# A change to a kernel

A Trainium2 kernel in raw Bass. Each change is traced through the code before it is run; then its result is given, and at the end why.

## The inputs

From the reference program:

~~~python
D_MODEL = 1024
BATCH = 1
SEQ = 256
DEPTH = 2
GRID_W = 64
CTX_LEN = 256
HEAD_DIM = 64
MIX_WIDTH = D_MODEL
A_HEADS = MIX_WIDTH // (2 * HEAD_DIM)
A_WIDTH = A_HEADS * HEAD_DIM
DECAY_LORA = 64
ICLR_LORA = 64
GATE_LORA = 128
B_HEADS = MIX_WIDTH // (2 * HEAD_DIM)
B_KV_HEADS = 2
WINDOW = 128
BLOCK = 128
C_HEADS = MIX_WIDTH // (2 * HEAD_DIM)
NA_KH = 8
NA_KW = 16
NA_QC = 16
NA_KC = 32
D_HEADS = MIX_WIDTH // (2 * HEAD_DIM)
D_KV_HEADS = 2
D_FF = 4 * D_MODEL
ROPE_BASE = 10000.0
NORM_EPS = 1e-6
GN_EPS = 64e-5
NEG_INF = -1e30
ATTN_SCALE = HEAD_DIM ** -0.5
N_EVEN = (DEPTH + 1) // 2
N_ODD = DEPTH // 2
A_IN = 3 * A_WIDTH + 2 * DECAY_LORA + 2 * ICLR_LORA + GATE_LORA
B_IN = (B_HEADS + 2 * B_KV_HEADS) * HEAD_DIM
C_IN = 3 * C_HEADS * HEAD_DIM
D_IN = (D_HEADS + 2 * D_KV_HEADS) * HEAD_DIM
EVEN_IN = A_IN + B_IN
ODD_IN = C_IN + D_IN
DEPTH_2 = 1
NSA_HEADS = 8
NSA_KV_GROUPS = 2
NSA_GROUP = NSA_HEADS // NSA_KV_GROUPS
NSA_HEAD_DIM = 64
ROPE_THETA = 500000.0
def setup_inputs(seed=0):
    out = dict(first_inputs(seed))
    for name, value in second_inputs(seed + 1).items():
        if name != "x":
            out[name + "_2"] = value
    return out
def setup_inputs(seed=0):
    import zlib
    import numpy as np
    out = dict(_drawn_inputs(seed))
    spreads = {}
    factors = {'a_w2': 8.0,
     'a_a0': 4.377,
     'a_gn_w': 3.195,
     'a_gn_b': 6.48,
     'b_sink': 8.0,
     'd_q_gain': 8.0,
     'd_k_gain': 8.0,
     'norm_mix_w_2': 4.207,
     'cmp_pe_k_2': 64.0,
     'cmp_pe_v_2': 64.0,
     'ret_gn_w_2': 8.0,
     'norm_ffn_w_2': 13.117,
     'ffn_conv_b_2': 26.881,
     'norm_final_w_2': 7.788,
     'c_rpb': 3.006}
    for name, (base, spread) in spreads.items():
        noise = np.random.default_rng([zlib.crc32(name.encode()), seed]).standard_normal(out[name].shape)
        drawn = base * np.exp(spread * noise) if base else spread * noise
        out[name] = jnp.asarray(drawn.astype(out[name].dtype))
    for name, factor in factors.items():
        out[name] = (out[name] * factor).astype(out[name].dtype)
    return out
~~~

## The kernel

This version passes the check below. Parts that the changes do not touch are left out, as marked.

~~~python
def program(nc, I, C, out):
    import math
    import concourse.bass as bass
    from concourse import mybir
    from contextlib import ExitStack
    F32, F32R = mybir.dt.float32, mybir.dt.float32r
    ALU = mybir.AluOpType
    ACT = mybir.ActivationFunctionType
    AX = mybir.AxisListType
    MUL, ADD, SUB, MAX = ALU.mult, ALU.add, ALU.subtract, ALU.max
    ctx = ExitStack()
    AREA = 53200
    WIN = []
    with ExitStack() as under:
        for i in range(AREA // 2048):
            WIN.append(under.enter_context(nc.sbuf_tensor(f"window{i}", [128, 2048], F32R)))
    arena = ctx.enter_context(nc.sbuf_tensor("arena", [128, AREA], F32))
    extra = ctx.enter_context(nc.sbuf_tensor("extra", [128, 3584], F32))
# ... lines 19 to 26 left out
        def add(self, fn, after=(), compute=True, place=None):
# ... lines 28 to 42 left out
        def last(self):
            return None if self.tail is None else (self, self.tail)
    PE, VE, SC, GP, SP = Queue("pe", False), Queue("ve", True), Queue("sc", True), Queue("gp", True), Queue("sp", False)
    ENG = [PE, VE, SC, GP]
    def done():
        return [q.last() for q in ENG if q.last() is not None]
    def barrier():
        t = done()
        for q in ENG:
            q.owed = [x for x in t if x[0] is not q] + q.owed
    n_sem = [0]
    def new_sem():
        n_sem[0] += 1
        return ctx.enter_context(nc.semaphore(f"s_d{n_sem[0]}"))
    def load(q, pairs, after=()):
        s = new_sem()
        for i, (dst, src) in enumerate(pairs):
            q.add(lambda e, dst=dst, src=src: e.dma_start(dst, src).then_inc(s, 16) and None,
                  after if i == 0 else (), compute=False)
        return ("dma", s, 16 * len(pairs))
    top = [0]
    def sb(*shape):
        n = 1
        for x in shape:
            n *= x
        a = arena[:, top[0]:top[0] + n]
        top[0] += n
        assert top[0] <= AREA, top[0]
        if len(shape) == 2:
            a = a.rearrange("p (a b) -> p a b", a=shape[0])
        elif len(shape) == 3:
            a = a.rearrange("p (a b c) -> p a b c", a=shape[0], b=shape[1])
        return a
    def sb_aligned(*shape):
        top[0] = (top[0] + 2047) // 2048 * 2048
        return sb(*shape)
    def rr(a, dt=None):
        c = a.offset % AREA
        span = sum((n - 1) * step for step, n in list(a.ap)[1:])
        assert c // 2048 == (c + span) // 2048 < len(WIN), (c, span)
        w = WIN[c // 2048][:, :]
        if dt is not None:
            w = w.bitcast(dt)
        ap = [list(x) for x in a.ap]
        ap[0][0] = w.ap[0][0]
        return bass.AP(tensor=w.tensor, offset=(a.offset // AREA) * 2048 + c % 2048, ap=ap)
    class Pair:
        def __init__(self, hi, lo):
            self.hi, self.lo = hi, lo
    idle = [(b, ()) for b in banks]
    def take():
        assert idle, "no bank"
        return idle.pop(0)
    def give(b, *t):
        idle.append((b, t))
    def mm(o, l, r, start=True, stop=True, after=(), skip=False):
        return PE.add(lambda e: e.matmul(o, l, r, start=start, stop=stop, skip_group_check=skip), after)
    def tr(o, i, idn, after=()):
        return PE.add(lambda e: e.transpose(o, i, idn), after)
    def act(o, i, f, after=(), **k):
        return SC.add(lambda e: e.activation(o, i, f, **k), after)
    def tt(o, a, b, op, after=(), q=VE):
        return q.add(lambda e: e.tensor_tensor(o, a, b, op), after)
    def ts(o, a, s1, s2, op0, op1=None, after=(), q=VE):
        if op1 is None:
            return q.add(lambda e: e.tensor_scalar(o, a, s1, None, op0), after)
        return q.add(lambda e: e.tensor_scalar(o, a, s1, s2, op0, op1), after)
    def stt(o, a, s, b, op0, op1, after=(), q=VE):
        return q.add(lambda e: e.scalar_tensor_tensor(out=o, in0=a, scalar=s, in1=b, op0=op0, op1=op1), after)
    def cp(o, i, after=(), q=VE):
        if q is SC:
            return act(o, i, ACT.Copy, after)
        return q.add(lambda e: e.tensor_copy(o, i), after)
    def recip(o, i, after=()):
        return VE.add(lambda e: e.reciprocal(o, i), after)
    def rmax(o, i, after=()):
        return VE.add(lambda e: e.tensor_reduce(o, i, AX.X, MAX), after)
    def zero(o, after=(), q=GP, v=0.0):
        return q.add(lambda e: e.memset(o, v), after)
    flip = [0]
    def ev(o, i, after=()):
        flip[0] ^= 1
        return cp(o, i, after, SC if flip[0] else VE)
    def split(raw, hi, lo, after, q=None):
        t = act(rr(hi), raw, ACT.Copy, after)
        return tt(rr(lo), raw, rr(hi, F32), SUB, [t], q=q or VE)
    xt_at = top[0]
    XT, XH = sb(8, 512), sb(8, 512)
    X = Pair(XH, XT)
# ... lines 132 to 134 left out
    HIGH = [sb(2048) for _ in range(3)]
# ... lines 136 to 139 left out
    GB = sb(2, 1024)
    VC = sb(512)
    MOD = [sb(48, 2), sb(48, 2)]
    DER = sb(8, 8, 2)
# ... lines 144 to 146 left out
    SV = sb(8, 32)
    arow, arow_free = [sb(256), sb(256)], [None, None]
    sel = sb(2)
    tiny = sb(64)
    ident = sb(128)
    bones = sb(128)
    JUNK = extra[:, 2560:3584]
    ring_sem = [new_sem() for _ in range(NSLOT)]
# ... lines 155 to 160 left out
    def wload(parts):
        s = live[ring_at[0] % len(live)]
        ring_at[0] += 1
        for i, (dst, src) in enumerate(parts(RING[s])):
            SP.add(lambda e, dst=dst, src=src, s=s: e.dma_start(dst, src).then_inc(ring_sem[s], 16) and None,
# ... lines 166 to 168 left out
        w.i, w.ap, w.tok, w.high = s, RING[s], ("dma", ring_sem[s], ring_n[s]), None
        return w
    def wfree(w, t):
        ring_free[w.i] = (t,)
        if w.high is not None:
            high_free[w.high] = (t,)
# ... lines 175 to 179 left out
        raw, hi = w.ap[:, 0:n], HIGH[i][:, 0:n]
        sc, ve = early[0] or (None, None)
# ... lines 182 to 184 left out
        w.high, w.tok = i, t
        return hi
    def cols(W, c0, n, k0=0, nk=8, whole=False):
        src = W[k0 * 128:(k0 + nk) * 128, c0:c0 + n].rearrange("(k p) f -> p k f", p=128)
        w = wload(lambda r: [(r[:, 0:nk * n].rearrange("p (k f) -> p k f", k=nk), src)])
        w.v = w.ap[:, 0:nk * n].rearrange("p (k f) -> p k f", k=nk)
        if whole:
            early[0] = (SC.ops[-1], VE.ops[-1]) if VE.ops else None
        else:
            w.v = Pair(part_ways(w, nk * n).rearrange("p (k f) -> p k f", k=nk), w.v)
        w.nk = nk
        return w
    def cols_of(W, pieces, nk=8):
        tot = sum(n for _, n in pieces)
        def parts(r):
# ... lines 200 to 210 left out
    def mm3(o, l, r, start, stop, after=()):
# ... lines 212 to 214 left out
    def fm(w, f0, x, n, after=()):
        b, free = take()
        for k in range(w.nk):
            t = mm3(b[:, 0:n], [a[:, k, f0:f0 + 128] for a in (w.v.hi, w.v.lo)], [a[:, k, 0:n] for a in (x.hi, x.lo)],
                    k == 0, k == w.nk - 1, [w.tok, *free, *after] if k == 0 else ())
        return b, t
    def tm(w, f0, nf, x, tok, after=()):
        b, free = take()
        s = slice(tok * 128, tok * 128 + 128)
        for k in range(w.nk):
            t = mm3(b[:, 0:nf], [a[:, k, s] for a in (x.hi, x.lo)], [a[:, k, f0:f0 + nf] for a in (w.v.hi, w.v.lo)],
                    k == 0, k == w.nk - 1, [w.tok, *free, *after] if k == 0 else ())
        return b, t
    def by_tokens(w, f0, x, ntok, tmp):
        b, t = fm(w, f0, x, ntok * 128)
        t = cp(tmp[:, 0:ntok * 128], b[:, 0:ntok * 128], [t], SC)
        give(b, t)
        b, free = take()
# ... lines 233 to 243 stand in the diff
    def vec(name, ap):
        nonlocal row
        n = ap.shape[0]
        place[name] = (row, n)
        done_ = 0
        while done_ < n:
            m = min(n - done_, 128 - row % 128)
            pairs.append((VR[row // 128][row % 128:row % 128 + m, :], ap[done_:done_ + m, :]))
            row += m
            done_ += m
    def rows(ap):
# ... lines 255 to 263 stand in the diff
        vec(g, I[g][0].rearrange("d (n q) -> (d n) q", q=128))
    vec("a_r_k", I["a_r_k"][0].rearrange("(n a) q -> n (a q)", a=2))
    for g in ("norm_mix_w_2", "norm_ffn_w_2", "ffn_conv_b_2"):
        vec(g, rows(I[g][0]))
    vec("norm_final_w_2", rows(I["norm_final_w_2"]))
# ... lines 269 to 272 left out
    for g in ("d_q_gain", "d_k_gain"):
        place[g] = (row, 1)
        for a in range(2):
            pairs.append((VR[row // 128][row % 128:row % 128 + 1, a * 64:a * 64 + 64], I[g]))
# ... lines 277 to 295 stand in the diff
            b, free = take()
            for k in range(8):
                q = 32 * (k % 4)
                t = mm(b[q:q + 32, 0:256], SV[:, k, :], w.v[:, k, :], k < 4, k >= 4, [w.tok, t_sv, *free] if k == 0 else ())
# ... lines 300 to 307 left out
            bias = col("b_ada" + str(i), 2 * s, 2).unsqueeze(2).to_broadcast([128, 2, 2])
            t = tt(MOD[i][:, 2 * s:2 * s + 2, :], b[:, 0:4].rearrange("p (a s) -> p a s", s=2), bias, ADD, [t])
            give(b, t)
            yield t
    def run(*gens):
        gens = list(gens)
        while gens:
# ... lines 315 to 321 stand in the diff
                going.append(gens.pop(0))
# ... lines 323 to 335 stand in the diff
            for j in range(4):
                t = mm(b[:, j * 128:j * 128 + 128], vecs(half * 4 + j).to_broadcast([128, 128]), ident,
                       after=[*after, *free] if j == 0 else ())
            t = ev(dst[:, half * 512:half * 512 + 512], b[:, :], [t])
            give(b, t)
        return t
# ... lines 342 to 349 left out
    def rstd_of(x, n, eps, k, junk, after=()):
# ... lines 351 to 355 left out
    def turn(src, ntok, dst, gain=None, shift=None, after=(), nf=8):
        for k in range(ntok):
            for q in range(0, nf, 4):
# ... lines 359 to 362 left out
                hi, lo = [a[:, q:q + 4, k * 128:k * 128 + 128] for a in (dst.hi, dst.lo)]
# ... lines 364 to 380 left out
    def normed(k, gain, shift, before=None, after=()):
        t = before(k) if before else None
        yield
        t = act(JUNK, H[:, k, :], ACT.Square, [t, *after], accum_out=RS[:, k, 0:1])
        yield
        t = ts(RS[:, k, 1:2], RS[:, k, 0:1], 1.0 / 1024, 1e-6, MUL, ADD, [t])
        t = act(RS[:, k, 1:2], RS[:, k, 1:2], ACT.Sqrt, [t])
# ... lines 388 to 412 stand in the diff
        return [VE.last()]
    def residual(O, after=()):
        def add(k):
            t = VE.add(lambda e: e.tensor_reduce(RS[:, k, 0:1], SSQ[:, k, :], AX.X, ADD), [SC.last()])
# ... lines 417 to 421 left out
    def out_proj(parts, x, ntok, O, after, ready=None, add=False, gate=False):
        for c in range(4):
            bs = [take() for _ in range(ntok)]
            at, tot = 0, sum(p[2] for p in parts)
            for W, k0, nk in parts:
                w = cols(W, c * 256, 256, k0, nk)
                for k in range(nk):
                    for m_ in range(ntok):
                        b, free = bs[m_]
                        s = slice(m_ * 128, m_ * 128 + 128)
                        dep = [w.tok, *free, *after] if k == 0 else []
# ... lines 433 to 453 left out
    def ffn(i, ntok, xr):
# ... lines 455 to 457 left out
        O = sb(ntok, 1024)
        W = I["w_ff2"][i]
        gate = gate_cols(i, "g_post_ff", 5)
        for part in range(32 // nt):
            ready, later = [], []
# ... lines 463 to 487 left out
    def attend(items, after):
        NP, NT = 4, 3
        P = [GB.rearrange("p a b -> p (a b)")[:, i * 512:i * 512 + 512] for i in range(NP)]
# ... lines 491 to 493 left out
        ready, obank = {}, [None]
# ... lines 495 to 521 left out
        def second(i):
            it = items[i]
            b, free = take()
            for x, (c0, kw, _) in enumerate(it["kts"]):
                t = tr(b[0:kw, x * 128:x * 128 + 128], P[i % NP][:, c0:c0 + kw], ident,
                       [ready[i], *free] if x == 0 else ())
            p_free[i % NP] = (t,)
            nk = len(it["kts"])
            kw = max(k for _, k, _ in it["kts"])
            t = act(PT[i % NT][0:kw, 0:nk * 128], b[0:kw, 0:nk * 128], ACT.Copy, [t, *pt_free[i % NT], *(after if i < NT else ())])
            give(b, t)
            ready[i] = t
        def third(i):
# ... lines 535 to 539 left out
            for x, (c0, kw, v) in enumerate(it["kts"]):
                t = mm(b[po:po + 64, oc:oc + 128], v, PT[i % NT][0:kw, x * 128:x * 128 + 128],
                       it["begin"] and x == 0, it["end"] and x == len(it["kts"]) - 1,
                       [ready[i], *free] if x == 0 else ())
            pt_free[i % NT] = (t,)
# ... lines 545 to 557 stand in the diff
        t = mm(b[:, 0:n], R, x, after=[*after, *free])
        t1 = tt(tmp, b[:, 0:n], sin, MUL, [t])
        give(b, t1)
        tt(x, x, cos, MUL)
        for i, o in enumerate(outs or ()):
            s = slice(64 * i, 64 * i + 64)
            t = tt(o[s], x[s], tmp[s], ADD)
        return t if outs else tt(x, x, tmp, ADD)
    def head_sums(x, sq, n, after, scale=None):
        k = {} if scale is None else {"scale": scale}
        t = act(sq, x, ACT.Square, after, **k)
        b, free = take()
        t = mm(b[:, 0:n], bones, sq, after=[t, *free])
        return b, t
    stores = []
    at_x = lambda i: (lambda f, s: DER[:, i, f, s:s + 1], lambda f, s: MOD[i][:, f, s:s + 1])
    tiles = [normed(k, *at_x(0), after=[t_h]) for k in range(4)]
    for n in range(3):
# ... lines 576 to 581 stand in the diff
    m_layer = top[0]
    OT = sb_aligned(8, 512)
    m_out = top[0]
    pA = sb(15, 512)
    m_b = top[0]
    qB, qZ = sb(4, 256), sb(8, 512)
# ... lines 588 to 593 left out
    t_z = zero(qZ, done())
    t_c = load(SC, [(Rx, C["Rax"]), (cosx, C["cosax"]), (sinx, C["sinax"]), (wmask, C["wmask"]),
# ... lines 596 to 598 left out
    W = I["w_in_even"][0]
    xb = xr
    def a_proj():
        for j in range(15):
            if j % 2 == 0:
                w = cols(W, j * 128, min(256, 1920 - j * 128))
            b, t = fm(w, (j % 2) * 128, X, 512)
            if j % 2 or j == 14:
                wfree(w, t)
            o = pA[:, j, :].rearrange("p (s t) -> p s t", s=2)
            i = b[:, :].rearrange("p (s t) -> p s t", s=2)
            t = act(pA[:, j, :], b[:, :], ACT.Identity, [t], scale=mu0[:, j:j + 1])
            stt(o[:, :, 1:256], i[:, :, 0:255], col("a_mu_prev", j), o[:, :, 1:256], MUL, ADD, [t])
            t = stt(o[:, :, 0:255], i[:, :, 1:256], col("a_mu_next", j), o[:, :, 0:255], MUL, ADD)
            give(b, t)
            yield
# ... lines 615 to 628 left out
        t1 = ev(kB[:, g, :], b[:, :], [t])
# ... lines 630 to 634 left out
    t1 = ev(vB, b[:, :].rearrange("p (k f) -> p k f", k=4), [t])
    give(b, t1)
    b, free = take()
# ... lines 638 to 642 left out
    t = cp(snkb, b[:, 0:8], [t])
    give(b, t)
    tmp = sb(256)
    def b_rotate():
# ... lines 647 to 659 stand in the diff
            po, g = 64 * (h % 2), h // 4
            for qt in range(2):
                q = qZ[:, h, qt * 128:qt * 128 + 128]
                items.append(dict(
# ... lines 664 to 667 left out
        for h in (2 * pair, 2 * pair + 1):
            po, g = 64 * (h % 2), h // 4
            for qt in range(2):
                q = qZ[:, h, 256 + qt * 128:256 + qt * 128 + 128]
                items.append(dict(
                    n=256, mms=[(q, kB[:, g, 256:512], 0, 256)],
# ... lines 674 to 680 stand in the diff
    NCH = 4
    del live[1:]
    spare = [(xt_at, xt_at + 8192), (ring_top - 6144, high_top), (h_at, h_at + 4096), (gb_at, gb_at + 2048)]
    def sp(*shape):
# ... lines 685 to 687 left out
        for i, (a0, a1) in enumerate(spare):
# ... lines 689 to 696 left out
    for _ in range(4):
        z = Slot()
        z.P, z.Q, z.T, z.TT, z.LT, z.LK, z.MB, z.MK = [sp(NCH, 128) for _ in range(8)]
        zero(z.P, done())
        z.free = [zero(z.Q)]
# ... lines 702 to 712 left out
    tri, lvl = sp(2, 2, 128), sp(2, 6, 64)
# ... lines 714 to 716 left out
    t_c = load(SC, [(w2s, I["a_w2"][0].rearrange("d l c -> (d l) c")), (a2s, I["a_a2"][0].rearrange("d l c -> (d l) c")),
# ... lines 718 to 722 left out
    v4 = lambda b: b[:, :].rearrange("p (c t) -> p c t", t=128)
    twice = lambda a: a.unsqueeze(2).to_broadcast([128, NCH, 2, 64])
    two = lambda a: a.rearrange("p c (h t) -> p c h t", h=2)
    HV = [(0, 64), (64, 128)]
    def product(l, r, after):
        b, free = take()
        l, r = (x if isinstance(x, list) else [x] for x in (l, r))
        for c in range(NCH):
            for i in range(len(l)):
                t = mm(b[:, c * 128:c * 128 + 128], l[i](c), r[i](c), i == 0, i == len(l) - 1,
                       [*after, *free] if c == 0 and i == 0 else ())
        return b, t
    def turned(src, dst, after):
        b, free = take()
# ... lines 737 to 745 left out
    at_ = lambda m: (lambda c: m[:, c, :])
    def unit(z, p, d, half, prepared):
        ar, be, ka, Vbd, PN = AR[p % 2], BE[p % 2], KA[p % 2], VB[p % 2], PNs[p]
        c0 = half * NCH
        w0, w1 = c0 * 64, c0 * 64 + 256
        arv = ar[d].rearrange("p a (c t) -> p c a t", t=64)[:, c0:c0 + NCH]
        bev, kav, vv = (a[:, c0:c0 + NCH, :] for a in (c8(be[d]), c8(ka[d]), Vbd))
        for h0, h1 in HV:
            cp(z.P[h0:h1, :, h0:h1], bev[h0:h1], [*z.free, *prepared], SC)
# ... lines 755 to 771 stand in the diff
        tt(two(z.TT), two(z.LT), lm(1 - d, 0), MUL)
        t = tt(z.TT, idc, z.TT, SUB)
        yield
        for l in range(1, 6):
# ... lines 776 to 781 left out
            b2, t2 = product(at_(z.P), at_(z.TT), [t])
            if l < 5:
                t1 = tt(z.T, z.T, v4(b), SUB, [t1])
                give(b, t1)
# ... lines 786 to 792 stand in the diff
        yield
        b, t3 = product(at_(z.TT), at_(z.LT), [t2])
        t3 = act(z.P, v4(b), ACT.Copy, [t3], scale=-1.0)
        give(b, t3)
# ... lines 797 to 820 left out
        z.free = [t]
# ... lines 822 to 878 left out
        b, free = take()
# ... lines 880 to 887 left out
        dep = finished
        yacc, tmp = OT[:, p, :], pA[:, p, :]
# ... lines 890 to 912 left out
        b, free = take()
# ... lines 914 to 926 left out
        b, free = take()
# ... lines 928 to 950 left out
    barrier()
# ... lines 952 to 954 left out
    was = done()
    t_h = load_h(was)
    top[0] = m_out
    OP = Pair(sb_aligned(8, 512), OT)
    early[0] = (SC.ops[-1], VE.ops[-1])
    gate_rows(gate, 2, was)
    ready = [[split(OT[:, k, :], OP.hi[:, k, :], OT[:, k, :], was)] for k in range(8)]
    O = sb(4, 1024)
    out_proj([(I["w_out"][0], 0, 8)], OP, 4, O, (), ready, gate=True)
    add = residual(O, [t_h])
    gains(0, "g_pre_ff", 4, 1)
    ff_x = lambda i, d: (lambda f, s: DER[:, d, f, s:s + 1], lambda f, s: MOD[i][:, 24 + f, s:s + 1])
    xr = norm_turn(4, *ff_x(0, 1), add, [t_h, *was])
    barrier()
    top[0] = m_layer
    O = ffn(0, 4, xr)
    gains(1, "g_pre_mix", 1, 2)
    xr = norm_turn(4, lambda f, s: DER[:, 2, f, s:s + 1], lambda f, s: MOD[1][:, f, s:s + 1], residual(O), [PE.last()])
    barrier()
    top[0] = m_layer
    OT = sb_aligned(8, 256)
    m_c = top[0]
    Rx, cosx, sinx, cmask, flipm = sb(128), sb(256), sb(256), sb(256), sb(128)
    t_c = load(SC, [(Rx, C["Rax"]), (cosx, C["cosax"]), (sinx, C["sinax"]), (cmask, C["cmask"]), (flipm, C["flip"])], done())
    bias = sb(2, 8, 256)
    rp = I["c_rpb"]
    pairs = []
# ... lines 982 to 990 left out
    qD, qZ, kD, vD = sb(4, 256), sb(8, 256), sb(2, 512), sb(4, 128)
    zero(qC, done())
    t_z = zero(qZ)
    W = I["w_in_odd"][0]
# ... lines 995 to 1005 left out
        t1 = ev(kD[:, g, :], b[:, :], [t])
# ... lines 1007 to 1011 left out
    t1 = ev(vD, b[:, :].rearrange("p (k f) -> p k f", k=4), [t])
# ... lines 1013 to 1044 left out
    TMP, SQ = [sb(512) for _ in range(2)], [sb(512) for _ in range(2)]
    qg = sb(1)
    ts(qg, col("d_q_gain"), 0.125, None, MUL)
    def d_rotate(n_):
        tmp, sq = TMP[n_], SQ[n_]
        start, was = done(), ()
        for x, n, g, o in ([(qD[:, j, :], 256, qg, [qZ[:, 2 * j, :], qZ[:, 2 * j + 1, :]]) for j in range(4)] +
                           [(kD[:, j, :], 512, col("d_k_gain"), None) for j in range(2)])[n_::2]:
            b, t = head_sums(x, sq[:, 0:n], n, start)
            yield
            t = ts(tmp[:, 0:n], b[:, 0:n], 1.0 / 64, 1e-6, MUL, ADD, [t, *was])
            give(b, t)
            t = act(tmp[:, 0:n], tmp[:, 0:n], ACT.Sqrt, [t])
# ... lines 1058 to 1063 stand in the diff
    items = []
    for kind in "CD":
        for pair in range(4):
            for h in (2 * pair, 2 * pair + 1):
                po, g = 64 * (h % 2), h // 4
                for qt in range(2):
# ... lines 1070 to 1076 left out
                    dst = OT[:, (0 if kind == "C" else 4) + pair, :]
# ... lines 1078 to 1080 left out
    barrier()
    top[0] = m_c
    OP = Pair(sb_aligned(8, 256), OT)
    gate_rows(gate_cols(1, "g_post_mix", 2), 1, done())
    ready = []
    for k in range(0, 8, 2):
        ready += [[split(OT[:, k:k + 2, :], OP.hi[:, k:k + 2, :], OT[:, k:k + 2, :], ())]] * 2
    O = sb(2, 1024)
    out_proj([(I["w_out"][1], 0, 8)], OP, 2, O, (), ready, gate=True)
    gains(1, "g_pre_ff", 4, 3)
    xr = norm_turn(2, *ff_x(1, 3), residual(O), [PE.last()])
    barrier()
    top[0] = m_layer
    O = ffn(1, 2, xr)
    xr = norm_turn(2, lambda f, s: col("norm_mix_w_2", f), None, residual(O), [PE.last()])
# ... lines 1096 to 1115 stand in the diff
                    (w2v, I["cmp_w2_v_2"][0].rearrange("(t p) d -> p t d", p=128))], done())
    q, qZ = sb(4, 256), sb(8, 256)
    t_z = zero(qZ, done())
# ... lines 1119 to 1125 stand in the diff
        give(b, t)
    kv = {}
    for nm, c0 in (("kc", 512), ("vc", 640), ("ks", 768), ("kw", 1024)):
        kv[nm] = sb(2, 256)
# ... lines 1130 to 1139 left out
        t1 = ev(vsw[:, k, :], b[:, 0:256], [t])
        give(b, t1)
    wfree(w, t)
    gt = sb(2, 24)
    w = cols(W, 1280, 128)
    b, t = by_tokens(w, 0, X, 2, GB[:, 0, :])
    wfree(w, t)
# ... lines 1147 to 1194 stand in the diff
            po, g = 64 * (h % 2), h // 4
            for qt in range(2):
                s = slice(qt * 128, qt * 128 + 128)
                ql = qZ[:, h, s]
                n = 128 * (qt + 1)
                base = dict(po=po, oc=qt * 128, open=False, close=None, begin=False, end=False)
                items.append({**base, "n": 15, "mms": [(ql, kcT[:, g * 15:g * 15 + 15], 0, 15), (ident, cm[:, qt, 0:15], 0, 15)],
                              "m01": c01[:, qt, 0:15], "gate": gt[:, qt, 3 * h:3 * h + 1], "kts": [(0, 15, vcm[0:15, g, :])],
                              "begin": True, "open": h % 2 == 0 and qt == 0})
                for bi, (kn, vo) in enumerate((("ks", 0), ("kw", 128))):
                    items.append({**base, "n": n, "mms": [(ql, kv[kn][:, g, 0:n], 0, n), (ident, caus, n - 128, n)],
# ... lines 1206 to 1212 stand in the diff
            w = cols(Wb, c * 256, 256, 0, nk)
            for k in range(nk):
                for m_ in range(2):
                    b, free = bs[m_]
# ... lines 1217 to 1219 left out
            for m_ in range(2):
                g = ga[:, m_, g0 + c * 256:g0 + c * 256 + 256]
                z = Z[:, m_, c * 256:c * 256 + 256]
                if add:
                    t1 = tt(g, bs[m_][0][:, 0:256], g, MUL, [t])
                    tt(z, z, g, ADD)
# ... lines 1226 to 1273 stand in the diff
            if i == 0:
                t1 = mm(b[:, 0:256], s[:, 0:128], v(0), after=[t, *free])
# ... lines 1276 to 1300 stand in the diff
            b, t = tm(w, 0, 256, zT, m_, r)
            t1 = tt(H[:, m_, c * 256:c * 256 + 256], H[:, m_, c * 256:c * 256 + 256], b[:, 0:256], ADD, [t])
            give(b, t1)
        wfree(w, t)
    barrier()
    top[0] = m_layer
    xr = norm_turn(2, lambda f, s: col("norm_ffn_w_2", f), None, None, done())
    aT = Pair(sb_aligned(24, 256), sb(24, 256))
    U = [sb(256) for _ in range(4)]
    u_free, ready, later = [()] * 4, [], []
# ... lines 1311 to 1317 left out
    W = I["w_ffn_up_2"][0]
    first_w = done()
# ... lines 1320 to 1339 left out
    W = I["w_ffn_down_2"][0]
    O = sb(2, 1024)
    out_proj([(W, 0, 8), (W, 8, 8), (W, 16, 6)], aT, 2, O, (), ready)
    gw, junk, fin = sb(1024), sb(1024), sb(2, 1024)
# ... lines 1344 to 1350 left out
    for q_ in ENG + [SP]:
        if q_.chain:
            prev = None
            for op in q_.ops:
                if op.compute:
                    if prev is not None:
                        op.waits.append((q_, prev))
# ... lines 1358 to 1434 left out
    L = np.zeros((128, 2, 6, 64))
# ... lines 1436 to 1445 left out
    dec = np.zeros((128, 4, 384))
# ... lines 1447 to 1464 left out
    arrays, I, C = {}, {}, {}
# ... lines 1466 to 1468 left out
        I[name] = nc.dram_tensor("in_" + name, a.shape, mybir.dt.float32, kind="ExternalInput").ap()
    for name, a in tables().items():
        arrays["t_" + name] = a
        C[name] = nc.dram_tensor("t_" + name, a.shape, mybir.dt.float32, kind="ExternalInput").ap()
# ... lines 1473 to 1476 left out
~~~

## The check

Each version is built for the chip and then run in the instruction-level simulator with its race detector on. The run must end, and the outputs must be finite and agree with the reference within bounds. A version can fail by a data race, a semaphore race, a deadlock, NaN or inf, wrong values, a read of memory that it has not written, or a refusal by the build. The simulator fills memory that was never written with NaN and refuses most reads of bytes that still belong to an earlier tile.

## Change 1, to the kernel above

~~~diff
--- before.py
+++ after.py
@@ -233,11 +233,10 @@
         for k in range(ntok):
             t = tr(b[:, k * 128:k * 128 + 128], tmp[:, k * 128:k * 128 + 128], ident, [t, *free] if k == 0 else ())
         return b, t
-    t_id = load(SC, [(ident, C["ident"]), (bones, C["bones"]), (sel, C["sel"])])
+    t_id = load(SC, [(ident, C["ident"])])
     def load_h(after=()):
         return load(SC, [(H[:, 0:2, :], I["x"][0].rearrange("(t p) d -> p t d", p=128)),
                          (H[:, 2:4, :], I["ctx"][0].rearrange("(t p) d -> p t d", p=128))], after)
-    t_h = load_h()
     mark = top[0]
     VR = [sb(128) for _ in range(4)]
     place, row, pairs = {}, 0, []
@@ -255,9 +254,13 @@
         return ap.rearrange("(n q) -> n q", q=128)
     vec("c", rows(I["c"][0]))
     vec("c_ctx", rows(I["c_ctx"]))
-    for i in range(2):
-        for g in ("g_pre_mix", "g_post_mix", "g_pre_ff", "g_post_ff", "b_ada"):
-            vec(g + str(i), rows(I[g][i]))
+    t_v0 = load(SC, pairs + [(sel, C["sel"])])
+    pairs = []
+    for g in ("b_ada", "g_pre_mix", "g_post_mix", "g_pre_ff", "g_post_ff"):
+        r, n = row, I[g].shape[1] // 128
+        vec(g, I[g].rearrange("i (n q) -> (i n) q", q=128))
+        for i in range(2):
+            place[g + str(i)] = (r + i * n, n)
     for g in ("a_mu_prev", "a_mu_next", "a_k_k", "a_k_a", "a_gn_w", "a_gn_b"):
         vec(g, rows(I[g][0]))
     for g in ("a_w0", "a_a0"):
@@ -277,19 +280,24 @@
         row += 1
     assert row <= 512
     t_v = load(SC, pairs)
+    t_h = load_h()
+    t_bones = load(SC, [(bones, C["bones"])])
+    b, free = take()
+    t = tr(b[:, 0:16], VR[0][0:16, :], ident[0:16, 0:16], [t_v0, t_id, *free])
+    t0 = cp(VC[:, 0:16], b[:, 0:16], [t])
+    give(b, t0)
+    def col(name, j=0, n=1):
+        r = place[name][0]
+        return VC[:, r + j:r + j + n]
+    act(SV[:, :, 0], col("c", 0, 8), ACT.Silu, [t0, zero(SV, q=VE)])
+    t_sv = act(SV[:, :, 1], col("c_ctx", 0, 8), ACT.Silu)
     b, free = take()
     for i in range(4):
         n = min(128, row - i * 128)
-        t = tr(b[:, i * 128:i * 128 + n], VR[i][0:n, :], ident[0:n, 0:n], [t_v, t_id, *free] if i == 0 else ())
-    t = cp(VC[:, 0:row], b[:, 0:row], [t])
+        t = tr(b[:, i * 128:i * 128 + n], VR[i][0:n, :], ident[0:n, 0:n], [t_v, *free] if i == 0 else ())
+    t = cp(VC[:, 16:row], b[:, 16:row], [t])
     give(b, t)
-    def col(name, j=0, n=1):
-        r = place[name][0]
-        return VC[:, r + j:r + j + n]
-    t = act(SV[:, :, 0], col("c", 0, 8), ACT.Silu, [t, zero(SV)])
-    t_sv = act(SV[:, :, 1], col("c_ctx", 0, 8), ACT.Silu)
-    barrier()
-    top[0] = mark
+    t_vc = t
     def modulation(i, f0=0, f1=24):
         for s in range(f0, f1):
             w = cols(I["w_ada"][i], s * 256, 256, whole=True)
@@ -315,7 +323,7 @@
             for g in list(gens):
                 if next(g, done) is done:
                     gens.remove(g)
-    def staggered(gens):
+    def staggered_(gens):
         going, gens = [], list(gens)
         while gens or going:
             if gens:
@@ -323,13 +331,17 @@
             for g in list(going):
                 if next(g, done) is done:
                     going.remove(g)
+            yield
+    def staggered(gens):
+        run(staggered_(gens))
     def by(n, g):
         for i, x in enumerate(g):
             if i % n == n - 1:
                 yield x
+    gain_made = []
     def gains(i, g, part, d):
-        return stt(DER[:, d, :, :], MOD[i][:, part * 8:part * 8 + 8, :], 1.0,
-                   col(g + str(i), 0, 8).unsqueeze(2).to_broadcast([128, 8, 2]), ADD, MUL)
+        gain_made[:] = [stt(DER[:, d, :, :], MOD[i][:, part * 8:part * 8 + 8, :], 1.0,
+                            col(g + str(i), 0, 8).unsqueeze(2).to_broadcast([128, 8, 2]), ADD, MUL)]
     def spread(vecs, dst, after=()):
         for half in range(2):
             b, free = take()
@@ -388,25 +400,28 @@
         t = recip(RS[:, k, 2:3], RS[:, k, 1:2], [t])
         t = ts(DIAG[:, k, :], ident, RS[:, k, 2:3], None, MUL, None, after)
         yield
-        s = 0 if k < 2 else 1
+        s, made = 0 if k < 2 else 1, []
         for q in (0, 4):
             b, free = take()
             for j in range(4):
                 tp = mm(b[:, j * 128:j * 128 + 128], H[:, k, (q + j) * 128:(q + j) * 128 + 128], DIAG[:, k, :],
                         after=[t, *free] if j == 0 else ())
-            hi, lo = [a[:, q:q + 4, k * 128:k * 128 + 128] for a in (X.hi, X.lo)]
             for j in range(4):
                 o, i, g = X.lo[:, q + j, k * 128:k * 128 + 128], b[:, j * 128:j * 128 + 128], gain(q + j, s)
                 if q:
-                    t1 = act(o, i, ACT.Identity, [tp, *after], scale=g, bias=shift(q + j, s) if shift else 0.0)
+                    t1 = act(o, i, ACT.Identity, [tp, *after, *gain_made], scale=g, bias=shift(q + j, s) if shift else 0.0)
                 elif shift:
                     t1 = ts(o, i, g, shift(q + j, s), MUL, ADD, [tp, *after])
                 else:
                     t1 = ts(o, i, g, None, MUL, None, [tp, *after])
             give(b, t1)
-            if q == 0:
-                yield
-            split(lo, hi, lo, [t1])
+            made.append(t1)
+        yield
+        parts = [[a[:, q:q + 4, k * 128:k * 128 + 128] for a in (X.lo, X.hi)] for q in (0, 4)]
+        th = [act(rr(hi), lo, ACT.Copy, [t]) for (lo, hi), t in zip(parts, made)]
+        yield
+        for (lo, hi), t in zip(parts, th):
+            tt(rr(lo), lo, rr(hi, F32), SUB, [t])
         yield
     def norm_turn(ntok, gain, shift, before=None, after=()):
         staggered(normed(k, gain, shift, before, after) for k in range(ntok))
@@ -545,13 +560,13 @@
             if it["close"] is not None:
                 tv = cp(it["close"], b[:, 0:256], [t])
                 give(b, tv)
-        for i in range(len(items) + 3):
+        for i in range(len(items) + 4):
             if i < len(items):
                 first(i)
-            if 0 <= i - 2 < len(items):
-                second(i - 2)
             if 0 <= i - 3 < len(items):
-                third(i - 3)
+                second(i - 3)
+            if 0 <= i - 4 < len(items):
+                third(i - 4)
             yield
     def rotate(x, n, R, cos, sin, tmp, after, outs=None):
         b, free = take()
@@ -576,6 +591,7 @@
         for g in tiles:
             next(g)
     run(modulation(0, 0, 8))
+    top[0] = mark
     gains(0, "g_pre_mix", 1, 0)
     staggered(tiles)
     xr = [VE.last()]
@@ -647,13 +663,11 @@
         t = [t_c, *done()]
         for j in range(4):
             rotate(qB[:, j, :], 256, Rx, cosx, sinx, tmp, t, [qZ[:, 2 * j + i, 0:256] for i in range(2)])
-            t = [VE.last()]
             yield
         for g in range(2):
             rotate(kB[:, g, 0:256], 256, Rx, cosx, sinx, tmp, t)
-            t = [VE.last()]
-            yield
-        yield from attend(items, [VE.last()])
+            yield
+        yield from by(3, attend(items, [VE.last()]))
     items = []
     for pair in range(4):
         for h in (2 * pair, 2 * pair + 1):
@@ -674,7 +688,7 @@
                     sink=snkb[:, h:h + 1], po=po, oc=qt * 128, begin=True, end=True,
                     kts=[(k * 128, 128, vB[:, 2 + k, g * 64:g * 64 + 64]) for k in range(2)],
                     open=h % 2 == 0 and qt == 0, close=OT[:, 4 + pair, 256:512] if h % 2 and qt else None))
-    run(a_proj(), by(3, b_rotate()))
+    run(a_proj(), b_rotate())
     barrier()
     top[0] = m_b
     CH0 = math.exp(-0.5)
@@ -755,17 +769,22 @@
             cp(z.Q[h0:h1, :, h0:h1], kav[h0:h1], [*z.free, *prepared], GP)
         dep = [SC.last(), GP.last(), *prepared, *z.free]
         yield
-        for src, L, M in ((z.P, z.LT, z.MB), (z.Q, z.LK, z.MK)):
-            b, t = product(at_(src), at_(arv), dep)
-            tt(two(L), twice(v4(b)[:, :, 0:64]), two(tri[:, d, 0:1, :].to_broadcast([128, NCH, 128])), MUL, [t, t_c])
-            t1 = tt(two(M), twice(v4(b)[:, :, 64:128]), two(tri[:, d, 1:2, :].to_broadcast([128, NCH, 128])), MUL)
-            give(b, t1)
+        b, t = product(at_(z.P), at_(arv), dep)
+        tl = tt(two(z.LT), twice(v4(b)[:, :, 0:64]), two(tri[:, d, 0:1, :].to_broadcast([128, NCH, 128])), MUL, [t, t_c])
+        b2, t2 = product(at_(z.Q), at_(arv), dep)
+        t = cp(two(z.MB), twice(v4(b)[:, :, 64:128]), [tl], SC)
+        give(b, t)
+        cp(two(z.LK), twice(v4(b2)[:, :, 0:64]), [t2], SC)
+        t2 = cp(two(z.MK), twice(v4(b2)[:, :, 64:128]), (), SC)
+        give(b2, t2)
+        for m, i in ((z.LK, 0), (z.MB, 1), (z.MK, 1)):
+            tm_ = tt(two(m), two(m), two(tri[:, d, i:i + 1, :].to_broadcast([128, NCH, 128])), MUL, [t2, t_c], q=GP)
         yield
         lm = lambda d_, l: lvl[:, d_, l, :].unsqueeze(1).unsqueeze(1).to_broadcast([128, NCH, 2, 64])
         idc = ident.unsqueeze(1).to_broadcast([128, NCH, 128])
         b, free = take()
         for c in range(NCH):
-            t = tr(b[:, c * 128:c * 128 + 128], z.LT[:, c, :], ident, [VE.last(), *free] if c == 0 else ())
+            t = tr(b[:, c * 128:c * 128 + 128], z.LT[:, c, :], ident, [tl, *free] if c == 0 else ())
         tt(two(z.T), two(v4(b)), lm(d, 0), MUL, [t])
         give(b, VE.last())
         tt(z.T, idc, z.T, SUB)
@@ -786,7 +805,7 @@
             t = tt(z.TT, z.TT, v4(b2), SUB, [t2])
             give(b2, t)
             yield
-        b, t1 = product(at_(z.LK), at_(vv), [t])
+        b, t1 = product(at_(z.LK), at_(vv), [t, tm_])
         t1 = cp(z.Q, v4(b), [t1], SC)
         give(b, t1)
         t2 = turned(ar[d][:, 0, w0:w1], z.LT, [t])
@@ -1058,6 +1077,7 @@
             yield
             recip(tmp[:, 0:n], tmp[:, 0:n], [t])
             t = stt(x, x, g, tmp[:, 0:n], MUL, MUL)
+            yield
             rotate(x[:, 0:256], 256, Rx, cosx, sinx, tmp[:, 0:256], [t_c, t], o)
             yield
     run(c_proj(), d_rotate(0), d_rotate(1))
@@ -1096,20 +1116,14 @@
     barrier()
     top[0] = m_layer
     W = I["w_in_2"][0]
-    Z = sb(2, 1024)
+    oN, oNh = sb_aligned(4, 256), sb(4, 256)
     ga = sb(2, 2048)
+    qr, kr, vr, gr = sb(4, 256), sb(4, 256), sb(2, 1024), sb(2, 1024)
+    Rr, cosr, sinr, tmpr = sb(128), sb(256), sb(256), sb(256)
     m_n = top[0]
-    first_w = done()
-    for j in range(8):
-        w = cols(W, 4376 + j * 256, 256)
-        for k in range(2):
-            b, t = tm(w, 0, 256, X, k, first_w if j == 0 else ())
-            t1 = act(ga[:, k, j * 256:j * 256 + 256], b[:, 0:256], ACT.Sigmoid, [t])
-            give(b, t1)
-        wfree(w, t)
-    oN, oNh = sb_aligned(4, 256), sb(4, 256)
     Rn, cosn, sinn, caus, cm, c01 = sb(128), sb(256), sb(256), sb(128), sb(2, 16), sb(2, 16)
     w2k, w2v = sb(2, 128), sb(2, 64)
+    t_r = load(SC, [(Rr, C["Rret"]), (cosr, C["cosret"]), (sinr, C["sinret"])], done())
     t_c = load(SC, [(Rn, C["Rnsa"]), (cosn, C["cosnsa"]), (sinn, C["sinnsa"]), (caus, C["caus"]), (cm, C["cmpm"]), (c01, C["cmp01"]),
                     (w2k[:, :, 0:64], I["cmp_w2_k_2"][0].rearrange("(t p) d -> p t d", p=128)),
                     (w2k[:, :, 64:128], I["cmp_w2_k_2"][0].rearrange("(t p) d -> p t d", p=128)),
@@ -1119,7 +1133,7 @@
     for j in range(4):
         if j % 2 == 0:
             w = cols(W, j * 128, 256)
-        b, t = fm(w, (j % 2) * 128, X, 256)
+        b, t = fm(w, (j % 2) * 128, X, 256, xr)
         if j % 2:
             wfree(w, t)
         t = ts(q[:, j, :], b[:, 0:256], 0.125, None, MUL, None, [t])
@@ -1147,48 +1161,53 @@
     t1 = act(gt, b[:, 0:256].rearrange("p (k f) -> p k f", k=2)[:, :, 0:24], ACT.Sigmoid, [t])
     give(b, t1)
     tmp = sb(256)
-    t = [t_c, *done()]
-    for x, o in [(q[:, j, :], [qZ[:, 2 * j, :], qZ[:, 2 * j + 1, :]]) for j in range(4)] + \
-            [(kv[n_][:, g, :], None) for n_ in ("ks", "kw") for g in range(2)]:
-        rotate(x, 256, Rn, cosn, sinn, tmp, t, o)
-        t = [VE.last()]
     blk = sb(16, 2, 15)
     hid, hidT = sb(256), sb(2, 30)
     kcT, vcm = sb(30), sb(2, 64)
-    for nm, pe, w1 in (("kc", "cmp_pe_k_2", "cmp_w1_k_2"), ("vc", "cmp_pe_v_2", "cmp_w1_v_2")):
-        dep = done()
-        for h in range(2):
-            v = kv[nm][:, h, :].rearrange("p (c s) -> p s c", s=16)
-            for par in range(2):
-                s = slice(par * 64, par * 64 + 64)
-                for e_ in range(2):
-                    tt(blk[s, e_ * 8:e_ * 8 + 8, h, :], v[s, par::2, e_:e_ + 15],
-                       col(pe, e_ * 8, 8)[s].unsqueeze(2).to_broadcast([64, 8, 15]), ADD, dep)
-        b, free = take()
-        for half in range(2):
-            w = cols(I[w1][0], 0, 256, half * 8, 8, whole=True)
-            for k in range(8):
-                t = mm(b[0:30, 0:256], blk[:, half * 8 + k, :, :], w.v[:, k, :], half == 0 and k == 0, half == 1 and k == 7,
-                       [w.tok, VE.last(), *free] if k == 0 else ())
-            wfree(w, t)
-        t = act(hid[0:30, :], b[0:30, 0:256], ACT.Gelu_apprx_tanh, [t])
-        give(b, t)
-        b, free = take()
-        for k in range(2):
-            t = tr(b[:, k * 32:k * 32 + 30], hid[0:30, k * 128:k * 128 + 128], ident[0:30, 0:30], [t, *free])
-        t = cp(hidT, b[:, 0:64].rearrange("p (k c) -> p k c", k=2)[:, :, 0:30], [t])
-        give(b, t)
-        b, free = take()
-        if nm == "kc":
+    def n_prepare():
+        t = [t_c, t_z, *done()]
+        for x, o in [(q[:, j, :], [qZ[:, 2 * j, :], qZ[:, 2 * j + 1, :]]) for j in range(4)] + \
+                [(kv[n_][:, g, :], None) for n_ in ("ks", "kw") for g in range(2)]:
+            rotate(x, 256, Rn, cosn, sinn, tmp, t, o)
+            yield
+        for nm, pe, w1 in (("kc", "cmp_pe_k_2", "cmp_w1_k_2"), ("vc", "cmp_pe_v_2", "cmp_w1_v_2")):
+            dep = [SC.last(), VE.last()]
+            for h in range(2):
+                v = kv[nm][:, h, :].rearrange("p (c s) -> p s c", s=16)
+                for par in range(2):
+                    s = slice(par * 64, par * 64 + 64)
+                    for e_ in range(2):
+                        tt(blk[s, e_ * 8:e_ * 8 + 8, h, :], v[s, par::2, e_:e_ + 15],
+                           col(pe, e_ * 8, 8)[s].unsqueeze(2).to_broadcast([64, 8, 15]), ADD, dep)
+            b, free = take()
+            for half in range(2):
+                w = cols(I[w1][0], 0, 256, half * 8, 8, whole=True)
+                for k in range(8):
+                    t = mm(b[0:30, 0:256], blk[:, half * 8 + k, :, :], w.v[:, k, :], half == 0 and k == 0, half == 1 and k == 7,
+                           [w.tok, VE.last(), *free] if k == 0 else ())
+                wfree(w, t)
+                yield
+            t = act(hid[0:30, :], b[0:30, 0:256], ACT.Gelu_apprx_tanh, [t])
+            give(b, t)
+            yield
+            b, free = take()
             for k in range(2):
-                t = mm(b[:, 0:30], w2k[:, k, :], hidT[:, k, :], k == 0, k == 1, [t, t_c, *free])
-            t = cp(kcT, b[:, 0:30], [t])
-        else:
-            for h in range(2):
+                t = tr(b[:, k * 32:k * 32 + 30], hid[0:30, k * 128:k * 128 + 128], ident[0:30, 0:30], [t, *free])
+            t = cp(hidT, b[:, 0:64].rearrange("p (k c) -> p k c", k=2)[:, :, 0:30], [t])
+            give(b, t)
+            yield
+            b, free = take()
+            if nm == "kc":
                 for k in range(2):
-                    t = mm(b[0:15, h * 64:h * 64 + 64], hidT[:, k, h * 15:h * 15 + 15], w2v[:, k, :], k == 0, k == 1, [t, t_c, *free])
-            t = cp(vcm[0:15], b[0:15, 0:128].rearrange("p (h d) -> p h d", h=2), [t])
-        give(b, t)
+                    t = mm(b[:, 0:30], w2k[:, k, :], hidT[:, k, :], k == 0, k == 1, [t, t_c, *free])
+                t = cp(kcT, b[:, 0:30], [t])
+            else:
+                for h in range(2):
+                    for k in range(2):
+                        t = mm(b[0:15, h * 64:h * 64 + 64], hidT[:, k, h * 15:h * 15 + 15], w2v[:, k, :], k == 0, k == 1, [t, t_c, *free])
+                t = cp(vcm[0:15], b[0:15, 0:128].rearrange("p (h d) -> p h d", h=2), [t])
+            give(b, t)
+        yield from attend(items, [VE.last(), GP.last()])
     items = []
     for pair in range(4):
         for h in (2 * pair, 2 * pair + 1):
@@ -1206,7 +1225,32 @@
                                   "gate": gt[:, qt, 3 * h + 1 + bi:3 * h + 2 + bi],
                                   "kts": [(k * 128, 128, vsw[:, k, vo + g * 64:vo + g * 64 + 64]) for k in range(qt + 1)],
                                   "end": bi == 1, "close": oN[:, pair, :] if bi == 1 and h % 2 and qt else None})
-    run(attend(items, done()))
+    def r_proj():
+        for dst, c0, sc in ((qr, 1304, 1.0), (kr, 1816, 128 ** -0.5)):
+            for j in range(4):
+                if j % 2 == 0:
+                    w = cols(W, c0 + j * 128, 256)
+                b, t = fm(w, (j % 2) * 128, X, 256)
+                if j % 2:
+                    wfree(w, t)
+                t = ts(dst[:, j, :], b[:, 0:256], sc, None, MUL, None, [t])
+                give(b, t)
+                yield
+        turns = iter([qr[:, j, :] for j in range(4)] + [kr[:, j, :] for j in range(4)])
+        ready = [t_r, t]
+        for dst, c0, n in ((vr, 2328, 4), (gr, 3352, 4), (ga, 4376, 8)):
+            for j in range(n):
+                w = cols(W, c0 + j * 256, 256)
+                for k in range(2):
+                    b, t = tm(w, 0, 256, X, k)
+                    t1 = ev(dst[:, k, j * 256:j * 256 + 256], b[:, 0:256], [t])
+                    give(b, t1)
+                    if k:
+                        wfree(w, t)
+                        for x in [x for _, x in zip(range(1), turns)]:
+                            rotate(x, 256, Rr, cosr, sinr, tmpr, ready)
+                    yield
+    run(n_prepare(), r_proj())
     def branch(Wb, x, nk, g0, add, after):
         for c in range(4):
             bs = [take() for _ in range(2)]
@@ -1226,48 +1270,27 @@
                 else:
                     t1 = tt(z, bs[m_][0][:, 0:256], g, MUL, [t])
                 give(bs[m_][0], t1)
-    t = split(oN, oNh, oN, done())
-    branch(I["w_nsa_branch_2"][0], Pair(oNh, oN), 4, 0, False, [t])
+            yield
     barrier()
     top[0] = m_n
-    Rr, cosr, sinr = sb(128), sb(256), sb(256)
-    dec = sb(4, 384)
-    gw = sb(1024)
-    t_c = load(SC, [(Rr, C["Rret"]), (cosr, C["cosret"]), (sinr, C["sinret"]), (dec, C["dec"])], done())
-    spread(lambda k: col("ret_gn_w_2", k), gw, done())
-    qr, kr, vr, gr = sb(4, 256), sb(4, 256), sb(2, 1024), sb(2, 1024)
-    for dst, c0, sc in ((qr, 1304, 1.0), (kr, 1816, 128 ** -0.5)):
-        for j in range(4):
-            if j % 2 == 0:
-                w = cols(W, c0 + j * 128, 256)
-            b, t = fm(w, (j % 2) * 128, X, 256)
-            if j % 2:
-                wfree(w, t)
-            t = ts(dst[:, j, :], b[:, 0:256], sc, None, MUL, None, [t, *done()])
-            give(b, t)
-    for dst, c0, f in ((vr, 2328, ACT.Copy), (gr, 3352, ACT.Silu)):
-        for j in range(4):
-            w = cols(W, c0 + j * 256, 256)
-            for k in range(2):
-                b, t = tm(w, 0, 256, X, k)
-                t1 = act(dst[:, k, j * 256:j * 256 + 256], b[:, 0:256], f, [t])
-                give(b, t1)
-            wfree(w, t)
-    tmp = sb(256)
-    t = [t_c, *done()]
-    for x in [qr[:, j, :] for j in range(4)] + [kr[:, j, :] for j in range(4)]:
-        rotate(x, 256, Rr, cosr, sinr, tmp, t)
-        t = [VE.last()]
-    ST = [sb(384) for _ in range(2)]
-    oR, junk = sb(2, 1024), sb(256)
-    st_free = [(), ()]
-    for h in range(4):
-        s = ST[h % 2]
+    Z = sb(2, 1024)
+    dec, gw = sb(4, 384), sb(1024)
+    t_c = load(SC, [(dec, C["dec"])], done())
+    was = done()
+    t_n = split(oN, oNh, oN, ())
+    act(ga, ga, ACT.Sigmoid)
+    t_g = act(gr, gr, ACT.Silu)
+    ST = [sb(384) for _ in range(4)]
+    oR = sb(2, 1024)
+    a0, a1, a2 = tiny[:, 0:8], tiny[:, 8:16], tiny[:, 16:24]
+    def retention(h):
+        s = ST[h]
         b, free = take()
-        mm(b[:, 0:256], kr[:, h, 0:128], qr[:, h, :], after=[*done(), *free])
+        mm(b[:, 0:256], kr[:, h, 0:128], qr[:, h, :], after=[*was, *free])
         t = mm(b[:, 256:384], kr[:, h, 128:256], qr[:, h, 128:256])
-        t = tt(s, b[:, 0:384], dec[:, h, :], MUL, [t, t_c, *st_free[h % 2]])
-        give(b, t)
+        t = tt(s, b[:, 0:384], dec[:, h, :], MUL, [t, t_c])
+        give(b, t)
+        yield
         for i in range(2):
             b, free = take()
             v = lambda k: vr[:, k, h * 256:h * 256 + 256]
@@ -1276,25 +1299,46 @@
             else:
                 mm(b[:, 0:256], s[:, 128:256], v(0), True, False, [t, *free])
                 t1 = mm(b[:, 0:256], s[:, 256:384], v(1), False, True)
-                st_free[h % 2] = (t1,)
-            o = oR[:, i, h * 256:h * 256 + 256]
-            k0 = 4 * (2 * h + i)
-            a0, a1, a2 = [tiny[:, k0 + x:k0 + x + 1] for x in range(3)]
-            t1 = act(o, b[:, 0:256], ACT.Copy, [t1], accum_out=a0)
+            o, c = oR[:, i, h * 256:h * 256 + 256], 4 * i + h
+            t1 = act(o, b[:, 0:256], ACT.Copy, [t1], accum_out=a0[:, c:c + 1])
             give(b, t1)
-            ts(a0, a0, -1.0 / 256, None, MUL, None, [t1])
-            t1 = ts(o, o, a0, None, ADD)
-            t1 = act(junk, o, ACT.Square, [t1], accum_out=a1)
-            t1 = ts(a1, a1, 1.0 / 256, 1e-6, MUL, ADD, [t1])
-            t1 = act(a1, a1, ACT.Sqrt, [t1])
-            recip(a2, a1, [t1])
-            stt(o, o, a2, gw[:, h * 256:h * 256 + 256], MUL, MUL)
-            tt(o, o, gr[:, i, h * 256:h * 256 + 256], MUL)
+            ts(a0[:, c:c + 1], a0[:, c:c + 1], -1.0 / 256, None, MUL, None, [t1])
+            t1 = ts(o, o, a0[:, c:c + 1], None, ADD)
+            yield
+            act(JUNK[:, 0:256], o, ACT.Square, [t1], accum_out=a1[:, c:c + 1])
+        yield
+    run(branch(I["w_nsa_branch_2"][0], Pair(oNh, oN), 4, 0, False, [t_n, t_g]), staggered_(retention(h) for h in range(4)))
+    spread(lambda k: col("ret_gn_w_2", k), gw, was)
+    t = ts(a1, a1, 1.0 / 256, 1e-6, MUL, ADD, [SC.last()])
+    t = act(a1, a1, ACT.Sqrt, [t])
+    recip(a2, a1, [t])
     oT = Pair(*[XH[:, i:i + 4, :].rearrange("p a (b c) -> p (a b) c", b=2) for i in (0, 4)])
-    r = turn(oR, 2, oT, after=done())
-    branch(I["w_ret_branch_2"][0], oT, 8, 1024, True, r)
+    for i in range(2):
+        for h in range(4):
+            o, c = oR[:, i, h * 256:h * 256 + 256], 4 * i + h
+            t = stt(o, o, a2[:, c:c + 1], gw[:, h * 256:h * 256 + 256], MUL, MUL, [SC.last()] if c == 0 else ())
+            t = tt(o, o, gr[:, i, h * 256:h * 256 + 256], MUL, [t], q=GP)
+        for q in (0, 4):
+            b, free = take()
+            for j in range(4):
+                t1 = tr(b[:, j * 128:j * 128 + 128], oR[:, i, (q + j) * 128:(q + j) * 128 + 128], ident, [t, *free] if j == 0 else ())
+            hi, lo = [a[:, q:q + 4, i * 128:i * 128 + 128] for a in (oT.hi, oT.lo)]
+            give(b, split(b[:, :].rearrange("p (a c) -> p a c", a=4), hi, lo, [t1]))
+    r = [VE.last()]
     zT = Pair(*[XT[:, i:i + 4, :].rearrange("p a (b c) -> p (a b) c", b=2) for i in (0, 4)])
-    r = turn(Z, 2, zT, after=done())
+    def z_turn(c):
+        b, free = take()
+        for j in range(2):
+            for k in range(2):
+                t = tr(b[:, (2 * j + k) * 128:(2 * j + k) * 128 + 128], Z[:, k, c * 256 + j * 128:c * 256 + j * 128 + 128],
+                       ident, [VE.last(), *free] if j + k == 0 else ())
+        hi, lo = [a[:, 2 * c:2 * c + 2, :].rearrange("p a b -> p (a b)") for a in (zT.hi, zT.lo)]
+        give(b, split(b[:, :], hi, lo, [t]))
+        return [VE.last()]
+    for c, _ in enumerate(branch(I["w_ret_branch_2"][0], oT, 8, 1024, True, r)):
+        if c:
+            z_turn(c - 1)
+    r = z_turn(3)
     for c in range(4):
         w = cols(I["w_mix_out_2"][0], c * 256, 256)
         for m_ in range(2):
~~~

### Trace

1. The hunks in order.
- Loads: `t_id` shrinks to `ident`. `sel` moves to `t_v0`. `bones` gets its own `t_bones`, issued after `t_v`. `load_h` moves later.
- Vector rows: `b_ada` and the four gains are packed per name over both layers.
- Setup: VC is written as columns 0:16, then 16:row. The `barrier()` is removed and `top[0] = mark` moves behind `modulation(0, 0, 8)`. `t_vc` is added.
- `staggered_`, `gain_made`, and a re-staged `normed`.
- `attend`: lag 2/3 becomes 3/4.
- `b_rotate` pacing, and `d_rotate` gets one more yield.
- `unit`: SC evacuates MB, LK and MK, and GP masks them.
- Second model: new layout for oN, ga, qr, kr, vr, gr; `n_prepare` runs beside `r_proj`; `retention` runs beside `branch`; `z_turn`.

2. Row packing. `c` and `c_ctx` take rows 0..15, so `VR[0][0:16]` is exactly what `t_v0` brings. `b_ada` has 6144/128 = 48 rows per layer, so 96 rows: 16..111, with place `b_ada0`=16 and `b_ada1`=64. `g_pre_mix` follows at 112..127, then 128 onward. `vec` cuts at multiples of 128. Names and row numbers agree.

3. `t_v0` counts 16 × (len(pairs)+1), which includes `sel`. The first transpose on PE waits `[t_v0, t_id, *free]`. Later PE reads of `sel` and `ident` follow that wait on PE's own stream. The VE read of `ident` in DIAG comes after `cp(VC[:, 0:16], ..., [t])`, itself behind that transpose. Both constants are covered.

4. SV and VC. `zero(SV, q=VE)` and `t0` are both waited by the first Silu, and the chain loop at the end makes the second Silu follow. Modulation's mm waits `t_sv`. Its bias is read on VE, whose chained predecessor wrote `VC[:, 16:row]`. Does SC read DER or MOD too early without the barrier? `gain_made` is in the `act` wait list and sits after the MOD writes on VE. That closes, although `t_vc` itself has no reader.

5. Is VR reused too soon? `mark` is restored only after modulation is emitted. The VR readers are PE transposes, waited by the VC copies on VE. The visible writers above `mark`, such as `zero(qZ, done())` and the `load(..., done())` calls, come later with waits, and `act(pA...)` follows a later PE result. Nothing visible breaks.

6. `bones`. The original line was `t_id = load(SC, [(ident, ...), (bones, ...), (sel, ...)])`, with total 48, and the first transpose waited it. Now `t_bones = load(SC, [(bones, C["bones"])])` makes a fresh semaphore with one increment of 16. Who waits it? The visible reader is `t = mm(b[:, 0:n], bones, sq, after=[t, *free])` in `head_sums`, where `t` is the Square on SC and `free` is the bank's last reader. Neither names the DMA. No other added line names `t_bones`, and unchanged lines cannot name a variable that the former program did not define.

7. Could another wait cover it? `t_id`, `t_v0`, `t_v` and `t_h` are separate semaphores from separate `new_sem()` calls. `barrier()` and `done()` collect `q.last()` of PE, VE, SC and GP. `load` adds its DMA with `compute=False`, and its lambda returns `None` after the increment, so the DMA's landing is only in its own semaphore. A chained SC compute op orders computes, not DMA landing. Could a later SC load, waited as `t_c`, imply that the earlier one landed? The Trainium skill's DMA page says completion is not FIFO per issuing engine, and that only the full increment, not an intermediate value, means that all of a DMA's data has landed. So even at the `d_rotate` reads, long after the load, the write of `bones` and PE's read of it stay unordered. In time the data has probably landed, which makes NaN unlikely but leaves the missing order.

8. `normed`: the first part of q=0 gives token VE, the second SC. `made` keeps both; hi is copied on SC after each and lo is subtracted on VE after `th`. For tile 0 the offsets stay within one 2048-column window, as before. Ordered.

9. `attend` at trip i=4: first(4) uses P[0], and its `p_free` was set by second(0) at trip 3. Then second(1) writes PT[1]. Trip 7: second(4) writes PT[1], whose `pt_free` was set by third(1) at trip 5. Last trip, i=len+3: third(len-1). The rings hold. The statistics slots of `first` are in lines left out.

10. `unit`: LT is masked on VE (`tl`). The copy to MB waits `tl`, so SC and VE do not read bank b together. b2 is read by SC alone. GP touches only SBUF. The three masks wait `t2` and `t_c`, and `product(at_(z.LK), ..., [t, tm_])` waits the last GP mask; later PE reads of MB and MK sit behind it. Closed.

11. `r_proj`: `ready = [t_r, t]` holds the last kr write. Eight rotations are taken, one per finished j of vr and gr; each PE mm waits `t_r`, and VE's use of cosr follows that mm. `tmpr` is separate from n_prepare's `tmp`. `n_prepare` waits `t_c`, `t_z` and `done()`, and `attend` starts after VE and GP, hence after the last GB use.

12. `retention`: ST has four slots, one per h, and accumulator columns c = 4i+h are distinct 0..7. `stt` at c=0 waits SC.last(), covering squares, gr Silu and SC's part of gw. GP multiplies after `stt`, and the transposes wait GP. oT lies in XH and zT in XT, so the interleaved `z_turn` does not overwrite branch input. The Z halves are VE-written, and `VE.last()` is waited.

13. Weighing: all other new accesses inspected have a named wait. The one left open is PE's read of `bones` against its DMA write, whose semaphore nothing shown waits. That lack of order exists on every schedule, so the forecast is a report from the race detector on `bones`. The main doubt is whether the detector treats DMAs from one queue as ordered.

Verdict before the run: it fails with a data race (chance of passing: 20 in 100).

### Result

The version passed the check.

## Why change 1 passed

A near version failed with a data race:

~~~text
RaceCondition: Single-core race (core 0)
READ(arena) without proper synchronization with prior op WRITE(arena) which is DVE instruction #25, but this READ is only synchronized with DVE instructions through #20.
Prior Instruction I-4968 : DVE TensorScalarPtr wait:S[s_ve]>=24 out=[dt.float32@arena_set+29376:[[53200, 128], [1, 16]]] in=[dt.float32@arena_set+29200:[[53200, 128], [1, 16]], 1, dt.float32@arena_set+28784:[[53200, 128], [1, 8], [0, 2]]] op0=AluOpType.add reverse0=False op1=AluOpType.mult reverse1=False apply_transpose=False is_tensor_scalar_addr=False is_scalar_tensor_tensor=True is_tensor_tensor_scan=False negate_second_output=False  update:S[s_ve]++1
[cut]
~~~

From that version to this one:

~~~diff
--- before.py
+++ after.py
@@ -339,7 +339,8 @@
             if i % n == n - 1:
                 yield x
+    gain_made = []
     def gains(i, g, part, d):
-        return stt(DER[:, d, :, :], MOD[i][:, part * 8:part * 8 + 8, :], 1.0,
-                   col(g + str(i), 0, 8).unsqueeze(2).to_broadcast([128, 8, 2]), ADD, MUL)
+        gain_made[:] = [stt(DER[:, d, :, :], MOD[i][:, part * 8:part * 8 + 8, :], 1.0,
+                            col(g + str(i), 0, 8).unsqueeze(2).to_broadcast([128, 8, 2]), ADD, MUL)]
     def spread(vecs, dst, after=()):
         for half in range(2):
@@ -409,5 +410,5 @@
                 o, i, g = X.lo[:, q + j, k * 128:k * 128 + 128], b[:, j * 128:j * 128 + 128], gain(q + j, s)
                 if q:
-                    t1 = act(o, i, ACT.Identity, [tp, *after], scale=g, bias=shift(q + j, s) if shift else 0.0)
+                    t1 = act(o, i, ACT.Identity, [tp, *after, *gain_made], scale=g, bias=shift(q + j, s) if shift else 0.0)
                 elif shift:
                     t1 = ts(o, i, g, shift(q + j, s), MUL, ADD, [tp, *after])
~~~

The easiest place to break is the second half of each tile in `normed`. There SC reads the gain in DER through `scale=g`, and VE writes DER in `gains`.

The near version's message names that write. Output 29376 is `DER` with d = 0. The inputs are MOD[0] + 16 and VC column 112, which is `g_pre_mix0`. It is DVE instruction #25, and the reader knows DVE only through #20. The reader is cut from the message; likely it is the `q == 4` `act` on SC. Its wait `tp` follows the matmuls, whose `t` is the DIAG `ts`. Three stages of the tiles run before `gains`, so that token is older than the gain.

The kernel before the change had the same `act` without `gain_made`. There `split(lo, hi, lo, [t1])` for `q == 0` came first, and its SC copy waited for a VE `ts` issued after `gains`. Moving both splits behind both halves removed that cover.

`gain_made[:] = [stt(...)]` together with `[tp, *after, *gain_made]` gives SC a direct wait on #25. MOD, read as the bias, was written earlier on the chained VE queue.

The rule, from the message and the code: a reader on another engine needs a wait that reaches the write itself.

The trace in hindsight. The forecast was wrong. Step 7 turned the absence of a wait on `t_bones` into a race report, and step 13 said that the lack of order exists on every schedule, while naming as its main doubt whether the detector orders DMAs from one queue. The printed code does leave that semaphore unwaited. However, SC issues later loads such as `t_c = load(SC, [(Rx, C["Rax"]), ...` and `rotate` passes `t_c` to PE before the `head_sums` that read `bones`. The run passed, so the checker likely credits a later DMA of the same queue; no message shows this. Step 7 assumed the opposite for the checker from the Trainium skill's DMA page, which says completion is not FIFO per issuing engine. That page speaks of the chip, and the pass settles nothing there (not run).

Step 4 found the right line, `gain_made` in the `act` list, but did not say which wait it replaces. Step 8 called `normed` ordered from `made` and `th` alone and did not note that the early `split` had carried SC past `gains`.

To carry over. When a change moves a cross-engine copy later, check which other reads on that engine had relied on its wait, and that each now has a wait reaching its own producer. For a DMA whose semaphore nothing waits, keep the forecast for the checker apart from the DMA page's rule for the chip.
